# A change to a kernel

A Trainium2 kernel in raw Bass. Each change is traced through the code before it is run; then its result is given, and at the end why.

## The inputs

From the reference program:

~~~python
D_MODEL = 1024
BATCH = 1
SEQ = 256
DEPTH = 1
DEC_BATCH = 1
DEC_SEQ = 512
PAST_LEN = 128
GLA_HEADS = 4
GLA_DK = 64
GLA_DV = 128
GLA_GATE_RANK = 16
GLA_TAU = 16.0
GLA_CHUNK = 64
DIFF_HEADS = 4
DIFF_DH = 64
DIFF_DV = 2 * DIFF_DH
Q_BLOCK = 128
ROPE_THETA = 10000.0
N_EXPERTS = 16
EC_FACTOR = 2
D_EXPERT = 2 * D_MODEL
RMS_EPS = 1e-6
GLA_QK = GLA_HEADS * GLA_DK
GLA_V = GLA_HEADS * GLA_DV
DIFF_QK = DIFF_HEADS * 2 * DIFF_DH
DIFF_V = DIFF_HEADS * DIFF_DV
MIX_WIDTH = GLA_V + DIFF_V
IN_SIZES = (GLA_QK, GLA_QK, GLA_V, GLA_V, GLA_GATE_RANK, GLA_GATE_RANK, DIFF_QK, DIFF_QK, DIFF_V)
IN_WIDTH = sum(IN_SIZES)
kernel_name = "hymba_gla_diffattn_ec_moe_encoder"
_drawn_inputs = setup_inputs
def setup_inputs(seed: int = 0) -> dict:
    key = jax.random.key(seed)
    ks = jax.random.split(key, 24)
    f32 = jnp.float32
    nrm = lambda k, shape, scale: jax.random.normal(k, shape, f32) * scale
    gain = lambda k, n: 1.0 + 0.01 * jax.random.normal(k, (DEPTH, n), f32)
    return {
        "x_prompt": jax.random.normal(ks[0], (BATCH, SEQ, D_MODEL), f32),
        "x_sample": jax.random.normal(ks[1], (DEC_BATCH, DEC_SEQ, D_MODEL), f32),
        "norm1_g": gain(ks[2], D_MODEL),
        "w_in": nrm(ks[3], (DEPTH, D_MODEL, IN_WIDTH), D_MODEL ** -0.5),
        "gla_wg_f": nrm(ks[4], (DEPTH, GLA_GATE_RANK, GLA_QK), GLA_GATE_RANK ** -0.5),
        "gla_bg_f": nrm(ks[5], (DEPTH, GLA_QK), 0.1),
        "gla_wg_b": nrm(ks[6], (DEPTH, GLA_GATE_RANK, GLA_QK), GLA_GATE_RANK ** -0.5),
        "gla_bg_b": nrm(ks[7], (DEPTH, GLA_QK), 0.1),
        "gla_norm_g": gain(ks[8], GLA_DV),
        "qk_norm_q": gain(ks[9], DIFF_DH),
        "qk_norm_k": gain(ks[10], DIFF_DH),
        "lambda_q1": nrm(ks[11], (DEPTH, DIFF_DH), 0.1),
        "lambda_k1": nrm(ks[12], (DEPTH, DIFF_DH), 0.1),
        "lambda_q2": nrm(ks[13], (DEPTH, DIFF_DH), 0.1),
        "lambda_k2": nrm(ks[14], (DEPTH, DIFF_DH), 0.1),
        "diff_norm_g": gain(ks[15], DIFF_DV),
        "w_out": nrm(ks[16], (DEPTH, MIX_WIDTH, D_MODEL), MIX_WIDTH ** -0.5),
        "norm2_g": gain(ks[17], D_MODEL),
        "w_router": nrm(ks[18], (DEPTH, D_MODEL, N_EXPERTS), D_MODEL ** -0.5),
        "w_gate": nrm(ks[19], (DEPTH, N_EXPERTS, D_MODEL, D_EXPERT), D_MODEL ** -0.5),
        "w_up": nrm(ks[20], (DEPTH, N_EXPERTS, D_MODEL, D_EXPERT), D_MODEL ** -0.5),
        "w_down": nrm(ks[21], (DEPTH, N_EXPERTS, D_EXPERT, D_MODEL), D_EXPERT ** -0.5),
    }
def setup_inputs(seed=0):
    import zlib
    import numpy as np
    out = dict(_drawn_inputs(seed))
    spreads = {}
    factors = {'norm1_g': 3.751,
     'gla_bg_f': 3.957,
     'gla_bg_b': 3.818,
     'gla_norm_g': 28.106,
     'qk_norm_q': 5.307,
     'qk_norm_k': 6.133,
     'lambda_k2': 2.758,
     'diff_norm_g': 97.638,
     'norm2_g': 17.052}
    for name, (base, spread) in spreads.items():
        noise = np.random.default_rng([zlib.crc32(name.encode()), seed]).standard_normal(out[name].shape)
        drawn = base * np.exp(spread * noise) if base else spread * noise
        out[name] = __import__('jax').numpy.asarray(drawn.astype(out[name].dtype))
    for name, factor in factors.items():
        out[name] = (out[name] * factor).astype(out[name].dtype)
    return out
~~~

## The kernel

This version passes the check below. Parts that the changes do not touch are left out, as marked.

~~~python
from contextlib import ExitStack
import numpy as np
import concourse.bass as bass
from concourse import mybir
from concourse.alu_op_type import AluOpType as ALU
ACT = mybir.ActivationFunctionType
F32 = mybir.dt.float32
F32R = mybir.dt.float32r
U32 = mybir.dt.uint32
AX_X = mybir.AxisListType.X
P = 128
D = 1024
KD = D // P
T_PROMPT, T_SAMPLE = 256, 512
TOK = T_PROMPT + T_SAMPLE
NT = TOK // P
GROUPS = ((0, 2), (2, 4))
HEADS = 4
DK, DV = 64, 128
# ... lines 20 to 22 left out
SL = 512
C_QK, C_V, C_OG, C_LR = 0, 512, 1024, 1536
C_DQ, C_DK, C_DV = 1568, 2080, 2592
SLICES = (C_QK, C_V, C_DQ, C_OG, C_DK, C_DV)
FIRST = 2
BODY = 4 * NT
ORDER = (2, 3, 4, 5, 0, 1)
POS = {t: p for p, t in enumerate(ORDER)}
FILL = {1: [("unit", 0, 0)], 3: [("unit", 1, 0)],
        5: [("turn", 2, 0)], 6: [("turn", 3, 0)], 7: [("half", 2, 0)], 8: [("half", 3, 0)], 9: [("turn", 4, 0)],
# ... lines 33 to 40 stand in the diff
LAST_BANK = {(0, 0): 4, (0, 1): 5, (1, 0): 6, (1, 1): 1}
EPS = 1e-6
TAU = 16.0
LAM_INIT = 0.2
NE = 16
FE = 2 * D
CAP_P, CAP_S = 2 * T_PROMPT // NE, 2 * T_SAMPLE // NE
CAP = CAP_P + CAP_S
# ... lines 49 to 60 left out
def tile_at(i):
    return ORDER[i % NT] if i >= BODY - NT else i % NT
def roped_at(i):
    h, t = i // NT, i % NT
    v0 = h // 2 * NT
    if h % 2 == 0:
        return {3: (v0,), 4: (v0 + 1,), 5: (v0 + 2,)}.get(t, ())
    return {1: (v0 + 3, v0 + 4), 2: (v0 + 5,)}.get(t, ())
# ... lines 69 to 91 left out
class Chain:
    def __init__(self, eng, sem):
        self.eng, self.sem, self.n, self.base = eng, sem, 0, 0
# ... lines 95 to 99 left out
    def link(self, ins):
        self.mark(ins)
        self.own()
def build(nc, a, y_prompt, y_sample, h2_prompt, h2_sample):
    ctx = ExitStack()
    with ctx:
        def sb(name, shape, dt=F32):
            return ctx.enter_context(nc.sbuf_tensor(name, shape, dt))
        def sem(name):
            return ctx.enter_context(nc.semaphore(name))
        ps = ctx.enter_context(nc.psum_tensor("ps", [P, 8, 512], F32))
# ... lines 111 to 119 left out
        slice_raw = [at(f"slice_raw{j}", 16384 * (j + 1), [P, KD, SL]) for j in range(2)]
# ... lines 121 to 142 left out
        X = at("X", 139264, [P, NT, D])
# ... lines 144 to 173 left out
        ident = at("ident", 220160, [P, P])
# ... lines 175 to 192 left out
        topv = tabf[0:GR, 0:CAP_S]
        topi = tabf[0:GR, 64:64 + CAP_S].bitcast(U32)
        valr = tabf[0:CAP_S, 128:128 + CAP_S]
        idxr = tabf[0:CAP_S, 192:192 + CAP_S]
# ... lines 197 to 202 left out
        cand = at("cand", 211360, [P, 2 * CAP_S])
# ... lines 204 to 209 left out
        s_first, s_const = sem("gain_and_identity_loaded"), sem("constants_loaded")
        s_wrg, s_cand, s_clear, s_wr, s_eps, s_zero = sem("router_scaled"), sem("candidates_ready"), sem("tables_cleared"), sem("router_loaded"), sem("epsilon_written"), sem("states_cleared")
# ... lines 212 to 217 stand in the diff
        s_woh, s_wol = sem("w_out_high_part"), sem("w_out_low_part")
        s_late = sem("late_constants_loaded")
        s_dve, s_act, s_pool = sem("dve_step"), sem("act_step"), sem("pool_step")
# ... lines 221 to 234 left out
        s_s, s_mx, s_p, s_w, s_wt, s_wtc, s_pv, s_pvc = (sem(n) for n in
# ... lines 236 to 243 left out
        s_mt, s_mta, s_mtd, s_op, s_x1 = (sem(n) for n in
            ("mix_turned", "mixT_from_act", "mixT_from_dve", "out_projected", "residual_added"))
        s_rt2, s_hn2, s_tr2, s_h2a, s_h2d = (sem(n) for n in
# ... lines 247 to 250 left out
        s_vals = sem("top_values_listed")
        s_top, s_topT, s_route = sem("top_ready"), sem("top_turned"), sem("routes_ready")
# ... lines 253 to 302 left out
        def turn_bank(t):
            return fill_bank(("dturn", t, 0)) if ("dturn", t, 0) in FILLED else 0
        def diff_bank(t, f):
            x = ("dhalf", t, f)
# ... lines 307 to 317 left out
        def fill_read(x):
            p = POS[x[1]]
            return {"unit": (s_free_a, n_free_a - NT + 1 + p), "turn": (s_mla, p + 1), "dturn": (s_mtd, p + 1), "dhalf": (s_x1, 2 * p + x[2] + 1),
                    "half": (s_xa, HALVES.index(x) + 1 if x in HALVES else 0)}[x[0]]
        ATT = [(g, h, t) for g in (1, 0) for t in range(GROUPS[g][1]) for h in range(HEADS)]
        block = ctx.enter_context(nc.Block())
        @block.sync
        def _(sp):
            def load_rows(t):
                src = a["x_prompt"][0] if t < 2 else a["x_sample"][0]
                r = t if t < 2 else t - 2
                sp.dma_start(X[:, t, :], src[r * P:(r + 1) * P, :]).then_inc(s_x[t], 16)
            def load_slice(n):
                src = a["w_in"][0][:, SLICES[n]:SLICES[n] + SL].rearrange("(k p) n -> p k n", p=P)
# ... lines 332 to 338 stand in the diff
                         .rearrange("(k p) n -> p k n", p=P)).then_inc(s_wlr, 16)
            load_slice(1)
            with nc.allow_non_contiguous_dma(reason="256 gate biases, one a partition and head"):
                sp.dma_start(bg[0:DK, :], a["gla_bg_f"][0].rearrange("(h d) -> d h", d=DK)).then_inc(s_const, 16)
                sp.dma_start(bg[DK:P, :], a["gla_bg_b"][0].rearrange("(h d) -> d h", d=DK)).then_inc(s_const, 16)
            sp.dma_start(tabs[:].rearrange("p a b c -> p (a b c)"), a["rot"]).then_inc(s_const, 16)
            sp.dma_start(scanm[:], a["scan_mask"]).then_inc(s_const, 16)
            sp.dma_start(pmask[:].rearrange("p a b -> p (a b)"), a["pair_mask"]).then_inc(s_const, 16)
            with nc.allow_non_contiguous_dma(reason="two gains a partition"):
                sp.dma_start(ogc[:, 0:1], a["gla_norm_g"].rearrange("o p -> p o")).then_inc(s_const, 16)
                sp.dma_start(ogc[:, 1:2], a["diff_norm_g"].rearrange("o p -> p o")).then_inc(s_const, 16)
            for m, name in enumerate(("lambda_q1", "lambda_k1", "lambda_q2", "lambda_k2")):
                sp.dma_start(lamv[:, m, :], a[name][0:1, :].broadcast_to([P, DK])).then_inc(s_const, 16)
            for m, name in ((0, "qk_norm_q"), (2, "qk_norm_k")):
                sp.dma_start(gains[:, m, :], a[name][0:1, :].broadcast_to([P, DK])).then_inc(s_const, 16)
                for lo, hi in ((0, 32), (32, 0)):
                    sp.dma_start(gains[:, m + 1, lo:lo + 32], a[name][0:1, hi:hi + 32].broadcast_to([P, 32]))\
                        .then_inc(s_const, 16)
            for n in range(2, len(SLICES)):
                sp.wait_ge(s_unit, slice_end(n - 2))
                load_slice(n)
            def load_w_out(f):
                sp.dma_start(slice_raw[f][:], a["w_out"][0][:, f * SL:(f + 1) * SL]
                             .rearrange("(k p) n -> p k n", p=P)).then_inc(s_wout[f], 16)
            sp.wait_ge(s_unit, slice_end(len(SLICES) - 2))
            load_w_out(0)
            for t in ORDER[:4]:
                sp.wait_ge(s_unit, unit_of("tok", len(SLICES) - 1, t) + 1)
                load_rows(t)
            sp.wait_ge(s_unit, len(UNITS))
            load_w_out(1)
            for t in ORDER[4:]:
                load_rows(t)
            sp.dma_start(gnorm2[:], a["norm2_g"][0:1, :].broadcast_to([P, D])).then_inc(s_late, 16)
            sp.wait_ge(s_s, 1)
            sp.dma_start(wr[:], a["w_router"][0].rearrange("(k p) e -> p k e", p=P)).then_inc(s_wr, 16)
            with nc.allow_non_contiguous_dma(reason="1024 gains, eight a partition"):
                sp.dma_start(gcol[:], a["norm2_g"][0].rearrange("(k p) -> p k", p=P)).then_inc(s_wr, 16)
            def load_tile(n):
# ... lines 378 to 381 left out
                src = a[{"g": "w_gate", "u": "w_up", "d": "w_down"}[kind]][0][e, rows, cols]
                sp.dma_start(raw[:, n % RAW, :].rearrange("p (k c) -> p k c", k=2 if kind == "d" else 4),
                             src.rearrange("(k p) c -> p k c", p=P)).then_inc(s_land[n % RAW], 16)
            sp.wait_ge(s_mixa, NT)
            load_tile(5)
            sp.wait_ge(s_s, len(ATT))
            load_tile(6)
            load_tile(7)
            sp.wait_ge(s_pv, len(ATT))
            for n in range(3):
                load_tile(n)
            def store_rows(t):
                dst = y_prompt[0] if t < 2 else y_sample[0]
                r = t if t < 2 else t - 2
                sp.wait_ge(s_x1, 2 * (POS[t] + 1))
                sp.dma_start(dst[r * P:(r + 1) * P, :], X[:, t, :]).then_inc(s_out, 16)
            def store_h2(t):
                p = POS[t]
                sp.wait_ge(s_hn2, p + 1)
                rows = h2_prompt[t * P:(t + 1) * P, :] if t < 2 else h2_sample[(t - 2) * P:(t - 1) * P, :]
                sp.dma_start(rows, hn[:, p % 2, :]).then_inc(s_h2w[p % 2], 16)
# ... lines 403 to 405 left out
            sp.wait_ge(s_mt, NT)
# ... lines 407 to 411 left out
            for n in range(RAW, NTI):
                sp.wait_ge(s_wl, n - RAW + 1)
                load_tile(n)
            sp.wait_ge(s_out, 16 * NT)
            sp.wait_ge(s_add, 32 * NE)
            for b in range(2):
                sp.wait_ge(s_h2w[b], 16 * (NT // 2))
        @block.gpsimd
        def _(pool):
            ch = Chain(pool, s_pool)
# ... lines 422 to 468 left out
            def gather_sample(e):
                pool.indirect_dma_start(out=XE[0:CAP_S, :], out_offset=None, in_=h2_sample,
                                        in_offset=bass.IndirectOffsetOnAxis(ap=sidx[0:CAP_S, e:e + 1], axis=0))\
                    .then_inc(s_gat, 16)
            def gather_prompt(e):
                pool.indirect_dma_start(out=XE[CAP_S:CAP, :], out_offset=None, in_=h2_prompt,
# ... lines 475 to 480 left out
            def add_rows(e):
# ... lines 482 to 486 left out
                pool.indirect_dma_start(out=y_sample[0],
                                        out_offset=bass.IndirectOffsetOnAxis(ap=sidx[0:CAP_S, e:e + 1], axis=0),
                                        in_=Ys[e % 2][0:CAP_S, :], in_offset=None, compute_op=ALU.add)\
# ... lines 490 to 494 left out
            pool.wait_ge(s_clear, 2)
# ... lines 496 to 501 stand in the diff
            for j in range(2):
# ... lines 503 to 522 left out
        def _(pe):
            def bank(b):
                return ps[:, b, :]
            def turn_norm(t):
# ... lines 527 to 529 left out
                for k in range(KD):
                    mm = pe.transpose(ps[:, 4 + 2 * (t % 2) + k // 4, (k % 4) * P:(k % 4 + 1) * P],
                                      hn[:, t % 2, k * P:(k + 1) * P], ident[:])
# ... lines 533 to 640 left out
            pe.transpose(ps[:, 2, 0:KD], grow[:], ident[0:KD, 0:KD]).then_inc(s_gt, 1)
# ... lines 642 to 682 left out
            def fill(x):
# ... lines 684 to 688 left out
                if kind == "unit":
                    unit("tok", len(SLICES) - 1, t)
                elif kind == "turn":
                    pe.wait_ge(s_mixa, POS[t] + 1)
                    for k in range(4):
                        mm = pe.transpose(ps[:, bank_, k * P:(k + 1) * P], OA[:, k, t, :], ident[:])
                    mm.then_inc(s_mta_a, 1)
                elif kind == "dturn":
                    diff_turned(t)
                elif kind == "dhalf":
# ... lines 699 to 701 left out
            def gla_half(t, f, bank_, last):
                pe.wait_ge(s_mla, POS[t] + 1)
# ... lines 704 to 709 left out
            def diff_turned(t):
                pe.wait_ge(s_mix, POS[t] + 1)
                for k in range(4):
                    mm = pe.transpose(ps[:, turn_bank(t), k * P:(k + 1) * P], OD[:, t, k * P:(k + 1) * P], ident[:])
                mm.then_inc(s_mt, 1)
            def diff_half(v, f, first=4):
                pe.wait_ge(s_mtd, POS[v] + 1)
                for k in range(4, KD):
                    pe.wait_ge(s_woh, KD * f + k + 1)
                    pe.wait_ge(s_wol, KD * f + k + 1)
# ... lines 720 to 725 stand in the diff
                    t0, n = GROUPS[g]
                    if i >= 2:
                        pe.wait_ge(s_p, 2 * (i - 1))
# ... lines 729 to 734 left out
                if i < len(ATT):
                    for x in FILL.get(i, ()):
                        fill(x)
                if 3 <= i < len(ATT) + 3:
                    v = i - 3
                    n = GROUPS[ATT[v][0]][1]
# ... lines 741 to 744 left out
                        pe.wait_ge(s_wtc, v)
                    for k in range(n):
# ... lines 747 to 752 stand in the diff
                if i >= 4:
                    v = i - 4
                    g, h, t = ATT[v]
# ... lines 756 to 758 left out
                        pe.wait_ge(s_pvc, v)
                    for k in range(n):
# ... lines 761 to 776 stand in the diff
                    pe.wait_ge(s_wrg, 1)
                for k in range(KD):
                    if k % 4 == 0:
                        pe.wait_ge(s_h2d if k else s_h2a, p + 1)
# ... lines 781 to 791 stand in the diff
            router_logits(3)
            rows_turned(5)
            router_logits(4)
            pe.wait_ge(s_pvc, len(ATT))
            gla_half(0, 1, LAST_BANK[0, 1], None)
            router_logits(5)
# ... lines 798 to 801 left out
            for j in range(2):
                mm = pe.transpose(ps[0:GR, 7, (2 + j) * P:(3 + j) * P], afft[:, j].rearrange("p g e -> p (g e)"), ident[:])
            mm.then_inc(s_afT, 1)
            gla_half(1, 1, LAST_BANK[1, 1], None)
            pe.wait_ge(s_mtd, POS[0] + 1)
# ... lines 807 to 809 left out
            diff_half(1, 0, None)
            rows_turned(0)
# ... lines 812 to 822 stand in the diff
            mm.then_inc(s_afT, 1)
            def keep_busy(n):
# ... lines 825 to 831 stand in the diff
                    pe.wait_ge(s_gat, 32 * (e + 1))
                elif e >= 1:
                    pe.wait_ge(s_xtl, 2 * e + 1)
                for k in range(4 * half, 4 * half + 4):
                    mm = pe.transpose(ps[:, rows_bank(e, half), (k % 4) * CAP:(k % 4 + 1) * CAP],
                                      XE[0:CAP, k * P:(k + 1) * P], ident[0:CAP, 0:CAP])
# ... lines 838 to 910 left out
        def _(act):
            ch = Chain(act, s_act)
            act.preload_act_table_set("sqrt_and_others")
            act.dma_start(ident[:], a["ident"]).then_inc(s_first, 16)
            act.dma_start(grow[:], a["norm1_g"][0].rearrange("(k p) -> k p", p=P)).then_inc(s_first, 16)
            def root(out, sums, done):
                act.activation(out, sums, ACT.Sqrt, scale=1.0 / D, bias=eps[:, 0:1]).then_inc(done, 1)
# ... lines 918 to 932 stand in the diff
            def copy_unit(kind, s, t):
                u = unit_of(kind, s, t)
                b = unit_bank(u)
                act.wait_ge(s_unit, u + 1)
                if kind == "qk":
                    t0, n = (0, T_PROMPT) if t == 0 else (T_PROMPT, T_SAMPLE)
                    dst, sc = (Q, DK ** -0.5) if s < 2 else (K, 1.0)
                    for half in range(2):
                        h = 2 * (s % 2) + half
                        src = ps[half * DK:(half + 1) * DK, b, 0:n]
                        act.mul(dst[0:DK, h, t0:t0 + n], src, sc)
                        last = act.mul(dst[DK:P, h, t0:t0 + n], src, sc)
                elif kind == "lr":
                    t0, n = (0, T_PROMPT) if t == 0 else (T_PROMPT, T_SAMPLE)
                    last = act.copy(lrT[:, t0:t0 + n], ps[0:4 * RANK, b, 0:n])
                elif kind == "rope":
# ... lines 949 to 976 left out
            def softplus(h):
# ... lines 978 to 987 left out
                ch.link(act.activation(zT2[:], zT2[:], ACT.Exp, scale=-1.0))
                act.activation(zT2[:], zT2[:], ACT.Ln, bias=1.0).then_inc(s_sp, 1)
            def factors(h):
# ... lines 991 to 993 left out
                ch.mark(act.activation(qtil[:], zT1[:], ACT.Exp, scale=1.0 / TAU))
# ... lines 995 to 1013 left out
            def wout_high_part(f, k):
                act.wait_ge(s_wout[f], 16)
                act.mul(wout_high[f][:, k, :], slice_raw[f][:, k, :], ogc[:, k // 4:k // 4 + 1]).then_inc(s_woh, 1)
            act.wait_ge(s_eps, 1)
            norm_root(0)
            norm_root(1)
# ... lines 1020 to 1028 stand in the diff
            act.wait_ge(s_lrg, 1)
            act.copy(wlrh, wlr[:]).then_inc(s_lrh, 1)
            for c in range(4):
                norm_turned(c + 2)
                copy_unit("qk", c, 0)
            copy_unit("lr", 0, 0)
            for c in range(4):
                if c == 3:
                    high_parts(1)
# ... lines 1038 to 1041 left out
            for t in range(NT):
                if t == NT - 1:
                    high_parts(2)
# ... lines 1045 to 1050 left out
            for i in range(BODY):
                h, t = i // NT, i % NT
                turning = t == NT - 1 and h + 1 < HEADS
                if turning:
                    high_parts(FIRST + h + 1)
# ... lines 1056 to 1093 left out
            def diff_root(t):
                act.wait_ge(s_pvc, 4 * (POS[t] + 1))
                ch.link(act.activation(roots[:, t, 4:8], hsums[:, t, 4:8], ACT.Ln, scale=1.0 / DV, bias=eps[:, 0:1]))
                act.activation(roots[:, t, 4:8], roots[:, t, 4:8], ACT.Exp, scale=-0.5).then_inc(s_rtd, 1)
            def diff_high(t):
                act.wait_ge(s_mt, POS[t] + 1)
# ... lines 1100 to 1102 left out
            def gla_turned(t):
                x = ("turn", t, 0)
                act.wait_ge(s_mta_a, POS[t] + 1)
                act.copy(MTh[:, :, t * P:(t + 1) * P], ps[:, fill_bank(x), :].rearrange("p (k c) -> p k c", k=4))\
                    .then_inc(s_mha, 1)
            for i in range(len(ATT) + 4):
                if i < len(ATT):
# ... lines 1110 to 1114 left out
                    for m in range(2):
                        act.activation(prob[i % 3][:, m, 0:n], ps[:, 2 * (i % 2) + m, 0:n], ACT.Exp,
                                       bias=st[:, 56 + 2 * (i % 2) + m:57 + 2 * (i % 2) + m],
                                       accum_out=st[:, 60 + 2 * (i % 2) + m:61 + 2 * (i % 2) + m]).then_inc(s_p, 1)
# ... lines 1119 to 1126 left out
                if 3 <= i < len(ATT) + 3:
                    v = i - 3
                    n = GROUPS[ATT[v][0]][1]
# ... lines 1130 to 1134 left out
                if i >= 4:
                    v = i - 4
                    g, h, t = ATT[v]
# ... lines 1138 to 1142 left out
                for x in FILL.get(i, ()):
                    if x[0] == "dturn":
                        diff_high(x[1])
                if i - 1 in (1, 3):
                    copy_unit("tok", len(SLICES) - 1, ORDER[4] if i == 2 else ORDER[5])
                if i == 0:
                    gla_roots()
                for x in FILL.get(i + 1, ()):
                    if x[0] == "turn":
                        gla_turned(x[1])
                for k in HALF_LOWS.get(i + 1, ()):
# ... lines 1154 to 1160 stand in the diff
            def rows_root(v):
# ... lines 1162 to 1168 stand in the diff
            def h2_copied(v, f):
                p = POS[v]
                act.wait_ge(s_tr2, 2 * p + f + 1)
                if p >= 2:
                    act.wait_ge(s_lg, p - 1)
                act.copy(h2T[p % 2][:, 4 * f:4 * f + 4, :], ps[:, 2 + f, :].rearrange("p (k c) -> p k c", k=4))\
                    .then_inc(s_h2d if f else s_h2a, 1)
# ... lines 1176 to 1193 stand in the diff
                if n >= CONV:
                    act.wait_ge(s_used, n - CONV + 1)
# ... lines 1196 to 1200 left out
            def gated(e):
# ... lines 1202 to 1204 left out
                for half in range(2):
                    c = slice(half * 512, (half + 1) * 512)
                    act.mul(Ys[e % 2][0:CAP_S, c], ps[0:CAP_S, 4 + half, :], gate[0:CAP_S, e:e + 1])
                    act.mul(Yp[e % 2][0:CAP_P, c], ps[CAP_S:CAP, 4 + half, :], gate[CAP_S:CAP, e:e + 1])\
# ... lines 1209 to 1236 left out
            act.mul(Ys[e % 2][0:CAP_S, 0:512], ps[0:CAP_S, 4, :], gate[0:CAP_S, e:e + 1])
            act.mul(Yp[e % 2][0:CAP_P, 0:512], ps[CAP_S:CAP, 4, :], gate[CAP_S:CAP, e:e + 1]).then_inc(s_y, 1)
            act.wait_ge(*tile_used("d", NQ - 1))
            act.mul(Yp[e % 2][0:CAP_P, 512:D], ps[CAP_S:CAP, 5, :], gate[CAP_S:CAP, e:e + 1]).then_inc(s_y, 1)
        @block.vector
        def _(dve):
            ch = Chain(dve, s_dve)
            def low_parts(n, steps=range(KD)):
                for k in steps:
                    dve.wait_ge(s_wih, KD * n + k + 1)
                    dve.scalar_tensor_tensor(slice_low[n % 2][:, k, :], slice_raw[n % 2][:, k, :], gcol1[:, k:k + 1],
                                             wih[:, k, :].bitcast(F32), ALU.mult, ALU.subtract).then_inc(s_wil, 1)
            def normed(t):
                dve.wait_ge(s_rt1, t + 1)
                ch.link(dve.reciprocal(st[:, 16 + t:17 + t], st[:, 16 + t:17 + t]))
                if t >= 2:
# ... lines 1253 to 1260 stand in the diff
                                      HTh[:, 4 * f:4 * f + 4, t * P:(t + 1) * P].bitcast(F32),
                                      ALU.subtract).then_inc(s_ht_d, 1)
# ... lines 1263 to 1274 left out
            def sums(h):
                dve.wait_ge(s_sp, h + 1)
                dve.wait_ge(s_zb, 2 * h + 2)
                ch.link(dve.tensor_tensor(zT2[:], zT1[:], zT2[:], ALU.subtract))
# ... lines 1279 to 1301 left out
            def mask(h, g):
# ... lines 1303 to 1306 left out
                for d in range(2):
                    src = ps[:, (6 if g == 0 else 4) + d, 0:n * P]
# ... lines 1309 to 1338 left out
            def inverse_roots(v):
# ... lines 1340 to 1342 left out
                ch.link(dve.scalar_tensor_tensor(work, sums, DK * EPS, root, ALU.add, ALU.mult))
                ch.link(dve.scalar_tensor_tensor(work, work, -0.5 / DK, root, ALU.mult, ALU.mult))
# ... lines 1345 to 1355 left out
            def gla_squares(h):
                dve.wait_ge(s_oc, 2 * (h + 1))
                ch.link(dve.tensor_tensor(squareA[:], OA[:, h].rearrange("p t c -> p (t c)"),
# ... lines 1359 to 1362 left out
            def wout_low_part(f, k):
                dve.wait_ge(s_woh, KD * f + k + 1)
                dve.scalar_tensor_tensor(wout_low[f][:, k, :], slice_raw[f][:, k, :], ogc[:, k // 4:k // 4 + 1],
                                         wout_high[f][:, k, :].bitcast(F32), ALU.mult, ALU.subtract)\
# ... lines 1367 to 1375 stand in the diff
            dve.tensor_tensor(wlr[:], wlr[:], gcol1.unsqueeze(2).broadcast_to([P, KD, 2 * RANK]), ALU.mult)\
                .then_inc(s_lrg, 1)
            norm_low(2)
            normed(4)
            norm_low(3)
            normed(5)
            norm_low(4)
            dve.wait_ge(s_lrh, 1)
            dve.tensor_tensor(wlrl, wlr[:], wlrh.bitcast(F32), ALU.subtract).then_inc(s_lrl, 1)
            norm_low(5)
            low_parts(1)
# ... lines 1387 to 1393 left out
            ch.mark(dve.tensor_tensor_reduce(lamv[:, 0, :], lamv[:, 0, :], lamv[:, 1, :], 1.0, 0.0,
# ... lines 1395 to 1399 left out
            ch.link(dve.tensor_tensor(nlam[:, 0:1], nlam[:, 3:4], nlam[:, 2:3], ALU.subtract))
            ch.mark(dve.tensor_scalar(nlam[:, 0:1], nlam[:, 0:1], -LAM_INIT, None, ALU.add))
# ... lines 1402 to 1465 left out
            def gla_turned_low(t):
                dve.wait_ge(s_mha, POS[t] + 1)
                dve.tensor_tensor(MTl[:, t, :, :], ps[:, fill_bank(("turn", t, 0)), :]
                                  .rearrange("p (k c) -> p k c", k=4),
                                  MTh[:, :, t * P:(t + 1) * P].bitcast(F32), ALU.subtract).then_inc(s_mla, 1)
            def gla_half_added(x):
# ... lines 1472 to 1474 left out
                dst = X[:, t, f * 512:(f + 1) * 512]
                dve.tensor_tensor(dst, dst, ps[:, fill_bank(x), :], ALU.add).then_inc(s_xa, 1)
            def diff_mixed(t):
                dve.wait_ge(s_rtd, POS[t] + 1)
# ... lines 1479 to 1482 left out
            def diff_low(t):
                dve.wait_ge(s_mta, POS[t] + 1)
                dve.tensor_tensor(MTl[:, t, :, :], ps[:, turn_bank(t), :].rearrange("p (k c) -> p k c", k=4),
                                  MTh[:, :, t * P:(t + 1) * P].bitcast(F32), ALU.subtract).then_inc(s_mtd, 1)
            def diff_half_added(v, f):
                dve.wait_ge(s_op, 2 * POS[v] + f + 1)
                dve.wait_ge(s_x[v], 32)
                x = X[:, v, f * 512:(f + 1) * 512]
                dve.tensor_tensor(x, x, ps[:, diff_bank(v, f), :], ALU.add).then_inc(s_x1, 1)
            def beside(i):
# ... lines 1493 to 1495 left out
                for x in FILL.get(i + 2, ()):
                    if x[0] == "turn":
                        gla_mixed(x[1])
                for x in FILL.get(i, ()):
                    if x[0] == "turn":
# ... lines 1501 to 1508 stand in the diff
                for k in HALF_LOWS.get(i, ()):
# ... lines 1510 to 1514 left out
                if i >= 10 and (i - 10) % 4 == 0:
                    diff_mixed(ORDER[(i - 10) // 4])
            for i in range(len(ATT) + 2):
                if i < len(ATT):
                    n = GROUPS[ATT[i][0]][1] * P
                    b = 2 * (i % 2)
                    dve.wait_ge(s_s, i + 1)
                    if i >= 2:
                        dve.wait_ge(s_p, 2 * (i - 1))
                    dve.tensor_reduce(st[:, 56 + b:58 + b], ps[:, b:b + 2, 0:n], AX_X, ALU.max, negate=True)\
                        .then_inc(s_mx, 1)
                if 1 <= i <= len(ATT):
                    v = i - 1
                    b = 2 * (v % 2)
                    dve.wait_ge(s_p, 2 * v + 2)
                    if v >= 2:
                        dve.wait_ge(s_w, v - 1)
                    ch.link(dve.reciprocal(st[:, 160 + b:162 + b], st[:, 60 + b:62 + b]))
                    dve.tensor_tensor(st[:, 164 + b:165 + b], st[:, 161 + b:162 + b], nlam[:, 0:1],
                                      ALU.mult).then_inc(s_c, 1)
                if i >= 2:
                    v = i - 2
                    n = GROUPS[ATT[v][0]][1] * P
# ... lines 1538 to 1544 left out
            def rows_normed(v):
                p = POS[v]
                r = roots2[:, root_place(v):root_place(v) + 1]
                if p < 4:
                    dve.wait_ge(s_rt2, p + 1)
                    ch.link(dve.reciprocal(r, st[:, 16 + v:17 + v]))
# ... lines 1551 to 1554 left out
                dve.scalar_tensor_tensor(hn[:, p % 2, :], X[:, v, :], r, gnorm2[:],
                                         ALU.mult, ALU.mult).then_inc(s_hn2, 1)
            def root_refined(v):
                dve.wait_ge(s_rt2, POS[v] + 1)
# ... lines 1559 to 1561 left out
            def h2_copied(v):
                p = POS[v]
                dve.wait_ge(s_tr2, 2 * p + 2)
                if p >= 2:
                    dve.wait_ge(s_lg, p - 1)
                dve.tensor_copy(h2T[p % 2][:, 4:8, :], ps[:, 3, :].rearrange("p (k c) -> p k c", k=4)).then_inc(s_h2d, 1)
# ... lines 1568 to 1570 left out
            def affinity_shifted(part, lg, root, stat, n):
                shape = list(part.shape)
                ch.link(dve.tensor_tensor(part, lg, root.broadcast_to(shape), ALU.mult))
                ch.link(dve.tensor_reduce(stat, part, AX_X, ALU.max))
                dve.tensor_tensor(part, part, stat.unsqueeze(len(shape) - 1).broadcast_to(shape), ALU.subtract)\
                    .then_inc(s_lmx, 1)
            def affinity_scaled(part, stat, n):
                shape = list(part.shape)
                dve.wait_ge(s_lex, n)
                ch.link(dve.tensor_reduce(stat, part, AX_X, ALU.add))
# ... lines 1581 to 1590 stand in the diff
            rows_normed(3)
            h2_copied(5)
# ... lines 1593 to 1601 left out
            def top_eight(rows, c, values, n, more):
                dve.max(topv[rows, c:c + 8], values).then_inc(s_top, 1)
                dve.wait_ge(s_top, n)
                ch.link(dve.max_index(topi[rows, c:c + 8], topv[rows, c:c + 8], values))
                if more:
                    ch.link(dve.match_replace(aff[rows, :], topv[rows, c:c + 8], values, -1.0))
            both = slice(0, CAP_S)
            dve.wait_ge(s_afT, 1)
            for c in range(0, CAP_S, 8):
                top_eight(both, c, ps[both, 7, 2 * P:4 * P] if c == 0 else aff[both, :], c // 8 + 1, c + 8 < CAP_S)
                if c == 8:
                    diff_low(1)
                elif c == 16:
                    diff_half_added(0, 0)
                elif c == 24:
                    diff_half_added(0, 1)
                elif c == 32:
                    root_refined(0)
                    rows_normed(0)
                elif c == 40:
# ... lines 1622 to 1627 stand in the diff
            prompt = afft[:, :, 2, 0:NE]
            dve.wait_ge(s_lg, NT)
            affinity_shifted(prompt, logit[:, :, 2, 0:NE], root_of[:, :, 2].unsqueeze(2), stat_of[:, :, 2], 2)
            rows_normed(1)
            affinity_scaled(prompt, stat_of[:, :, 2], 2)
            first, second = slice(0, NE), slice(32, 32 + NE)
            val, idx = cand[:, 0:CAP_S], cand[:, CAP_S:2 * CAP_S]
            n = CAP_S
            dve.wait_ge(s_topT, 1)
            ch.link(dve.tensor_copy(cand[0:n, :], ps[0:n, 7, 2 * P:3 * P]))
            ch.mark(dve.tensor_tensor(take[0:n, :], val[0:n, first], val[0:n, second], ALU.is_ge))
            ch.link(dve.scalar_tensor_tensor(shift[0:n, :], idx[0:n, first], -float(2 * P), idx[0:n, second],
                                             ALU.add, ALU.subtract))
            ch.link(dve.tensor_tensor(shift[0:n, :], shift[0:n, :], take[0:n, :], ALU.mult))
            dve.scalar_tensor_tensor(sidx[0:n, :], idx[0:n, second], float(2 * P), shift[0:n, :],
                                     ALU.add, ALU.add).then_inc(s_route, 1)
            ch.mark(dve.tensor_tensor(gate[0:n, 0:NE], val[0:n, first], val[0:n, second], ALU.max))
            rest = slice(CAP_S, GR)
            dve.wait_ge(s_afT, 2)
            for c in range(0, CAP_P, 8):
                top_eight(rest, c, ps[rest, 2, 0:2 * P] if c == 0 else aff[rest, :], CAP_S // 8 + c // 8 + 1, c + 8 < CAP_P)
# ... lines 1649 to 1726 left out
~~~

## The check

Each version is built for the chip and then run in the instruction-level simulator with its race detector on. The run must end, and the outputs must be finite and agree with the reference within bounds. A version can fail by a data race, a semaphore race, a deadlock, NaN or inf, wrong values, a read of memory that it has not written, or a refusal by the build. The simulator fills memory that was never written with NaN and refuses most reads of bytes that still belong to an earlier tile. The race detector takes semaphore waits and drains, with what follows from them, as order. Queue order serves between TensorE's matmuls and transposes, except in the row-tile case below; on another engine it does not order a compute instruction's write after an earlier compute instruction's read, whatever the distance. It also counts as data races, when nothing orders them, two engines on one PSUM bank and 32-partition quadrant, reads included; two matmuls from different row tiles of one tiling mode into one bank and quadrant; and two Pool instructions in which different Q7 cores both read or both write the same 16 partitions, the cores being counted from each operand's start partition. A wait on an engine's compute instruction covers its earlier compute instructions. Most reads of SBUF or PSUM bytes last written under another tensor's name are refused, padding included.

## Change 1, to the kernel above

~~~diff
--- before.py
+++ after.py
@@ -33,8 +33,8 @@
         10: [("turn", 5, 0)], 11: [("half", 4, 0)], 12: [("half", 2, 1)], 13: [("half", 3, 1), ("dturn", 2, 0)],
         14: [("half", 5, 0)], 15: [("half", 4, 1)], 16: [("half", 5, 1)], 17: [("dturn", 3, 0), ("dhalf", 2, 0)],
         18: [("dhalf", 2, 1)], 19: [("dturn", 4, 0), ("dhalf", 3, 0)], 20: [("dhalf", 3, 1)], 21: [("dhalf", 4, 0)],
-        22: [("dhalf", 4, 1)], 23: [("turn", 0, 0), ("dturn", 5, 0)], 24: [("turn", 1, 0)], 25: [("dhalf", 5, 0)],
-        26: [("dhalf", 5, 1)]}
+        22: [("dhalf", 4, 1), ("turn", 0, 0)], 23: [("dturn", 5, 0)], 24: [("dhalf", 5, 0)], 25: [("dhalf", 5, 1)],
+        26: [("turn", 1, 0)]}
 STEP = {x: i for i, xs in FILL.items() for x in xs}
 HALF_LOWS = {8: (0,), 9: (1,), 10: (2,), 11: (3,), 12: (4,), 13: (5,), 14: (6,), 15: (7,)}
 LAST_HALVES = ((0, 0), (0, 1), (1, 0), (1, 1))
@@ -212,6 +212,7 @@
         s_gt, s_gcol, s_lrg = sem("norm1_gains_turned"), sem("norm1_gains_copied"), sem("lowrank_weights_scaled")
         s_wlr, s_wg = sem("lowrank_weights_loaded"), sem("gate_weights_loaded")
         s_win = [sem(f"projection_slice_loaded{i}") for i in range(2)]
+        s_win0 = [sem(f"first_slice_part_loaded{i}") for i in range(KD // 2)]
         s_wih, s_wil = sem("slice_high_part"), sem("slice_low_part")
         s_lrh, s_lrl = sem("lowrank_high_part"), sem("lowrank_low_part")
         s_wout = [sem(f"w_out_half_loaded{i}") for i in range(2)]
@@ -332,7 +333,9 @@
                 sp.dma_start(slice_raw[n % 2][:], src).then_inc(s_win[n % 2], 16)
             load_rows(0)
             load_rows(1)
-            load_slice(0)
+            for j in range(KD // 2):
+                src = a["w_in"][0][2 * j * P:2 * (j + 1) * P, SLICES[0]:SLICES[0] + SL].rearrange("(k p) n -> p k n", p=P)
+                sp.dma_start(slice_raw[0][:, 2 * j:2 * j + 2, :], src).then_inc(s_win0[j], 16)
             for t in range(2, NT):
                 load_rows(t)
             sp.dma_start(wlr[:], a["w_in"][0][:, C_LR:C_LR + 2 * RANK]
@@ -496,6 +499,7 @@
             pool.wait_ge(s_top, CAP_S // 8)
             pool.tensor_copy(valr[0:NE, :], topv[0:NE, :])
             pool.tensor_copy(valr[32:32 + NE, :], topv[32:32 + NE, ::-1]).then_inc(s_vals, 1)
+            pool.wait_ge(s_vals, 1)
             pool.wait_ge(s_lg, NT)
             pool.memset(XTh[0][:, :, CAP:P].bitcast(F32), 0.0)
             pool.memset(XTl[0][:, :, CAP:P].bitcast(F32), 0.0)
@@ -720,6 +724,18 @@
                     mm = three(ps[:, diff_bank(v, f), :], MTh[:, k - 4, v * P:(v + 1) * P], MTl[:, v, k - 4, :],
                                wout_high[f][:, k, :], wout_low[f][:, k, :], k, first, KD - 1)
                 mm.then_inc(s_op, 1)
+            def rows_turned(v):
+                p = POS[v]
+                if p == 0:
+                    pe.wait_ge(s_p, 2 * len(ATT))
+                for f in range(2):
+                    pe.wait_ge(s_x1, 2 * p + f + 1)
+                    if p >= 1:
+                        pe.wait_ge(s_h2d if f else s_h2a, p)
+                    for k in range(4):
+                        mm = pe.transpose(ps[:, 2 + f, k * P:(k + 1) * P],
+                                          X[:, v, (4 * f + k) * P:(4 * f + k + 1) * P], ident[:])
+                    mm.then_inc(s_tr2, 1)
             for i in range(len(ATT) + 4):
                 if i < len(ATT):
                     g, h, t = ATT[i]
@@ -747,6 +763,8 @@
                         mm = pe.transpose(ps[:, 4, k * P:(k + 1) * P],
                                           wmix[v % 2][:, k * P:(k + 1) * P], ident[:])
                     mm.then_inc(s_wt, 1)
+                if i == len(ATT) + 3:
+                    rows_turned(2)
                 if i >= len(ATT):
                     for x in FILL.get(i, ()):
                         fill(x)
@@ -761,16 +779,6 @@
                         mm = pe.matmul(ps[:, 5, 0:DV], wT[v % 2][:, k, :],
                                        VD[:, t0 + k, h * DV:(h + 1) * DV], start=(k == 0), stop=(k == n - 1))
                     mm.then_inc(s_pv, 1)
-            def rows_turned(v):
-                p = POS[v]
-                for f in range(2):
-                    pe.wait_ge(s_x1, 2 * p + f + 1)
-                    if p >= 1:
-                        pe.wait_ge(s_h2d if f else s_h2a, p)
-                    for k in range(4):
-                        mm = pe.transpose(ps[:, 2 + f, k * P:(k + 1) * P],
-                                          X[:, v, (4 * f + k) * P:(4 * f + k + 1) * P], ident[:])
-                    mm.then_inc(s_tr2, 1)
             def router_logits(v):
                 c, p = logit_column(v), POS[v]
                 if p == 0:
@@ -781,11 +789,9 @@
                     mm = pe.matmul(ps[:, 7, c:c + NE], h2T[p % 2][:, k, :], wr[:, k, :],
                                    start=(k == 0), stop=(k == KD - 1))
                 mm.then_inc(s_lg, 1)
-            pe.wait_ge(s_p, 2 * len(ATT))
-            rows_turned(2)
-            rows_turned(3)
             pe.wait_ge(s_wtc, len(ATT))
             gla_half(0, 0, LAST_BANK[0, 0], None)
+            rows_turned(3)
             pe.wait_ge(*fill_read(last_in_bank(7)))
             router_logits(2)
             rows_turned(4)
@@ -812,11 +818,11 @@
             router_logits(0)
             diff_half(1, 1, None)
             rows_turned(1)
+            router_logits(1)
             pe.wait_ge(s_vals, 1)
             pe.transpose(ps[0:CAP_S, 7, 2 * P:2 * P + CAP_S], valr, ident[0:CAP_S, 0:CAP_S])
             pe.wait_ge(s_cand, 1)
             pe.transpose(ps[0:CAP_S, 7, 2 * P + CAP_S:3 * P], idxr, ident[0:CAP_S, 0:CAP_S]).then_inc(s_topT, 1)
-            router_logits(1)
             pe.wait_ge(s_aff, 2)
             for j in range(2):
                 mm = pe.transpose(ps[0:GR, 2, j * P:(j + 1) * P], afft[:, j].rearrange("p g e -> p (g e)"), ident[:])
@@ -825,7 +831,7 @@
                 for _ in range(n):
                     pe.matmul(ps[:, 0, :], wh[:, 0, 0:P], wh[:, 0, 0:512], start=True, stop=True)
             pe.wait_ge(s_wh, 1)
-            keep_busy(46)
+            keep_busy(34)
             pe.wait_ge(s_tables, 1)
             def turn_rows(e, half):
                 if half == 0:
@@ -918,15 +924,18 @@
             def high_parts(n, steps=range(KD)):
                 if n >= 1:
                     act.wait_ge(s_unit, slice_end(n - 1))
-                act.wait_ge(s_win[n % 2], 16 * (n // 2 + 1))
+                if n >= 1:
+                    act.wait_ge(s_win[n % 2], 16 * (n // 2 + n % 2))
                 for k in steps:
+                    if n == 0:
+                        act.wait_ge(s_win0[k // 2], 16)
                     act.mul(wih[:, k, :], slice_raw[n % 2][:, k, :], gcol1[:, k:k + 1]).then_inc(s_wih, 1)
             def norm_root(t):
                 act.wait_ge(s_x[t], 16)
                 ch.link(act.activation(junk1[:], X[:, t, :], ACT.Square, accum_out=st[:, t:t + 1]))
                 root(st[:, 16 + t:17 + t], st[:, t:t + 1], s_rt1)
-            def norm_turned(t):
-                for f in range(2):
+            def norm_turned(t, halves=(0, 1)):
+                for f in halves:
                     act.wait_ge(s_tr1, 2 * t + f + 1)
                     act.copy(HTh[:, 4 * f:4 * f + 4, t * P:(t + 1) * P],
                              ps[:, 4 + 2 * (t % 2) + f, :].rearrange("p (k c) -> p k c", k=4)).then_inc(s_ht_a, 1)
@@ -1020,9 +1029,14 @@
             act.wait_ge(s_gt, 1)
             act.copy(gcol1, ps[:, 2, 0:KD]).then_inc(s_gcol, 1)
             act.wait_ge(s_gcol, 1)
-            norm_turned(0)
-            norm_turned(1)
-            high_parts(0)
+            high_parts(0, (0,))
+            norm_turned(0, (0,))
+            norm_turned(0, (1,))
+            high_parts(0, (1,))
+            norm_turned(1, (0,))
+            high_parts(0, (2,))
+            norm_turned(1, (1,))
+            high_parts(0, range(3, KD))
             for t in range(2, NT):
                 norm_root(t)
             act.preload_act_table_set("natural_log_exp_and_others")
@@ -1154,7 +1168,6 @@
                     wout_high_part(1, k)
                 if i >= 8 and i % 4 == 0:
                     diff_root(ORDER[(i - 8) // 4])
-            diff_root(ORDER[NT - 1])
             def rows_squared(v):
                 act.wait_ge(s_x1, 2 * (POS[v] + 1))
                 ch.link(act.activation(junk[:], X[:, v, :], ACT.Square, accum_out=st[:, v:v + 1]))
@@ -1162,7 +1175,6 @@
                 rows_squared(v)
                 root(st[:, 16 + v:17 + v], st[:, v:v + 1], s_rt2)
             def rows_inverse_root(v):
-                rows_squared(v)
                 r = st[:, 32 + root_place(v):33 + root_place(v)]
                 ch.link(act.activation(r, st[:, v:v + 1], ACT.Ln, scale=1.0 / D, bias=eps[:, 0:1]))
                 act.activation(r, r, ACT.Exp, scale=-0.5).then_inc(s_rt2, 1)
@@ -1176,18 +1188,24 @@
             def affinity_exp(part, n):
                 act.wait_ge(s_lmx, n)
                 act.activation(part, part, ACT.Exp).then_inc(s_lex, 1)
+            h2_copied(2, 0)
+            diff_root(ORDER[NT - 1])
             act.preload_act_table_set("sqrt_and_others")
-            for v in ORDER[:4]:
+            rows_root(2)
+            for v in ORDER[1:4]:
                 h2_copied(v, 0)
                 rows_root(v)
             act.preload_act_table_set("natural_log_exp_and_others")
             diff_high(0)
             affinity_exp(afft[:, :, 0:2, 0:NE], 1)
             diff_high(1)
-            for v in ORDER[4:]:
-                rows_inverse_root(v)
-                h2_copied(v, 0)
-                h2_copied(v, 1)
+            rows_squared(0)
+            h2_copied(0, 0)
+            h2_copied(0, 1)
+            rows_inverse_root(0)
+            rows_squared(1)
+            h2_copied(1, 0)
+            rows_inverse_root(1)
             affinity_exp(afft[:, :, 2, 0:NE], 2)
             def split(n):
                 act.wait_ge(s_land[n % RAW], 16 * (n // RAW + 1))
@@ -1253,8 +1271,8 @@
                     dve.wait_ge(s_tr1, 2 * (t - 1))
                 dve.tensor_scalar(hn[:, t % 2, :], X[:, t, :], st[:, 16 + t:17 + t], None, ALU.mult)\
                     .then_inc(s_hn1, 1)
-            def norm_low(t):
-                for f in range(2):
+            def norm_low(t, halves=(0, 1)):
+                for f in halves:
                     dve.wait_ge(s_ht_a, 2 * t + f + 1)
                     dve.tensor_tensor(HTl[:, t, 4 * f:4 * f + 4, :],
                                       ps[:, 4 + 2 * (t % 2) + f, :].rearrange("p (k c) -> p k c", k=4),
@@ -1367,9 +1385,13 @@
                     .then_inc(s_wol, 1)
             normed(0)
             normed(1)
+            low_parts(0, (0,))
             norm_low(0)
-            norm_low(1)
-            low_parts(0)
+            low_parts(0, (1,))
+            norm_low(1, (0,))
+            low_parts(0, (2,))
+            norm_low(1, (1,))
+            low_parts(0, range(3, KD))
             normed(2)
             normed(3)
             dve.wait_ge(s_wlr, 16)
@@ -1501,8 +1523,7 @@
                         gla_turned_low(x[1])
                     elif x[0] == "half":
                         gla_half_added(x)
-                for x in FILL.get(i - 1, ()):
-                    if x[0] == "dturn":
+                    elif x[0] == "dturn":
                         diff_low(x[1])
                     elif x[0] == "dhalf":
                         diff_half_added(x[1], x[2])
@@ -1581,10 +1602,9 @@
                 ch.link(dve.reciprocal(stat, stat))
                 dve.tensor_tensor(part, part, stat.unsqueeze(len(shape) - 1).broadcast_to(shape), ALU.mult)\
                     .then_inc(s_aff, 1)
+            h2_copied(2)
+            gla_turned_low(1)
             diff_mixed(0)
-            diff_half_added(5, 0)
-            h2_copied(2)
-            diff_half_added(5, 1)
             h2_copied(3)
             rows_normed(2)
             h2_copied(4)
@@ -1622,6 +1642,7 @@
                     diff_half_added(1, 0)
                 elif c == 48:
                     diff_half_added(1, 1)
+            h2_copied(1)
             ch.mark(dve.tensor_copy(idxr[0:NE, :], topi[0:NE, :]))
             dve.tensor_copy(idxr[32:32 + NE, :], topi[32:32 + NE, ::-1]).then_inc(s_cand, 1)
             root_refined(1)
~~~

### Trace

1. Hunks, in order.
 - FILL steps 22 to 26: `turn 0` moves from 23 to 22, `dturn 5` stands alone at 23, `dhalf 5` moves to 24 and 25, `turn 1` moves to 26.
 - New semaphores `s_win0[0..3]`.
 - Sync: slice 0 arrives as four DMAs into `slice_raw[0]`.
 - Pool: `wait_ge(s_vals, 1)` after its own copies.
 - PE: `rows_turned` is defined earlier, with `s_p` inside it. `rows_turned(2)` moves to i = 27 (banks 2, 3), and `rows_turned(3)` goes after `gla_half(0, 0)`.
 - PE tail: `router_logits(1)` (bank 7) moves ahead of the `valr` and `idxr` transposes (bank 7). `keep_busy` drops to 34.
 - ACT: `high_parts` waits, halves in `norm_turned`, interleaved opening, reordered tail; `h2_copied(1, 1)` is dropped.
 - DVE: halves in `norm_low`, interleaved opening, `diff_low` and `diff_half_added` one step earlier, `h2_copied(2)` and `gla_turned_low(1)` after the loop, `h2_copied(1)` added.

2. Slice counts. `s_win[0]` now receives slices 2 and 4 (16, 32), and `s_win[1]` receives 1, 3, 5 (16, 32, 48). `16 * (n // 2 + n % 2)` gives n=1: 16, n=2: 16, n=3: 32, n=4: 32, n=5: 48. All match. For n=0, `s_win0[k // 2]` covers rows 2j and 2j+1, and each semaphore has one DMA, so a full 16 means landed, as the Trainium skill's DMA page states. DVE reads the same bytes behind `s_wih`, which follows ACT's wait. The columns are `SLICES[0]` for both forms. Closed.

3. Opening interleave: can ACT and DVE wait on each other? ACT order is wih 1, ht_a 1, ht_a 2, wih 2, ht_a 3, wih 3, ht_a 4, wih 4 to 8. DVE waits for wih 1, ht_a 1, ht_a 2, wih 2, ht_a 3, wih 3, ht_a 4, then the rest. The sequences agree. `normed(0)` and `normed(1)` still precede, so PE's transposes have their inputs. `gcol1` is written before `act.wait_ge(s_gcol, 1)`, and DVE sees it through `s_wih`. Closed.

4. FILL with the DVE reads moved from i-1 to i. `len(ATT)` is 24.
 - At 23, PE's `dturn 5` needs `s_mix` 4, from `diff_mixed(5)` in `beside(22)`. ACT's `diff_high(5)` runs in its own i = 23, and then DVE's `diff_low(5)` waits for it in `beside(23)`.
 - ACT's i = 23 needs the DVE reduction of 23, which the DVE loop issues first, and PE work on v = 20 and 19, whose DVE inputs are older. No cycle appears in the printed lines.
 - At 24, `dhalf(5, 0)` needs `s_mtd` 4, supplied by `beside(23)`. At 25, `dhalf(5, 1)` is added in `beside(25)`, the last DVE trip.
 - `turn 1` at 26: `gla_mixed(1)` comes at DVE i = 24, and `gla_turned_low(1)` after the loop.
 - ACT's `gla_turned(1)` is reached at its i = 25 through `FILL.get(i + 1)`; it waits on PE's i = 26 fill. PE's i = 26 first needs `wT` transposes of v = 23, whose `s_w` 24 comes from DVE i = 25, and PE's own waits on ACT's earlier copies of v = 22 and below. Lines 741 to 744 and 756 to 758 are partly left out, but the printed `s_wtc, v` and `s_pvc, v` decide: at i = 26, before the fill, only the v = 23 transpose waits stand. Its left-out guard may demand an earlier `s_wtc` (v = 21 or 22), made by ACT at i = 24 or 25 before `gla_turned`. Closed as far as printed.
 - `fill_bank` is left out. The count of fills is unchanged, and `fill_read` names the reader of each kind.

5. `rows_turned(2)` at i = 27 writes banks 2 and 3. The last scores there are i = 23, and `pe.wait_ge(s_p, 2 * len(ATT))` sits inside for p = 0. The exponentials follow the reductions through `st` bias, so both readers are done. `s_x1` 1 and 2 came long before. It now precedes the `s_pv` matmul of v = 23, so DVE's `h2_copied(2)` may write `h2T[0]` before that matmul. Whether `h2T` shares bytes with anything that matmul reads stands in left-out address lines, so nothing is concluded.

6. `h2_copied(1)` on DVE with `s_h2d` raised by two engines. Counts 1 to 4 are DVE, 5 is ACT (v = 0), 6 is DVE (v = 1). DVE's sixth waits `s_tr2` 12, which PE raises only after `pe.wait_ge(s_h2d, 5)` in `rows_turned(1)`. ACT's fifth waits for `s_tr2` 10, raised after PE waited for 4. Every increment is therefore ordered.
 Deadlock there: `rows_turned(1)` needs `s_x1` 11 and 12, supplied at c = 40 and 48 before `h2_copied(1)`. `diff_half(1, 1)` follows `router_logits(0)`, which needs ACT's two copies of v = 0, placed before `rows_squared(1)`. At c = 32 `root_refined(0)` needs `s_rt2` 5, and ACT's preceding copies need `rows_turned(0)`, for which `s_x1` 10 came at c = 24. It moves on.

7. The tail order on PE. Now:
 `rows_turned(1)`, `router_logits(1)` ending in `mm.then_inc(s_lg, 1)` (value 6), `pe.wait_ge(s_vals, 1)`, transpose of `valr` into `ps[0:CAP_S, 7, 2 * P:2 * P + CAP_S]`, `pe.wait_ge(s_cand, 1)`, transpose of `idxr` into the same bank, `s_topT`.
 DVE: `tensor_copy(idxr[32:...]).then_inc(s_cand, 1)`, `root_refined(1)`, `dve.wait_ge(s_lg, NT)`, then `affinity_shifted(prompt, logit[:, :, 2, 0:NE], ...)`, whose first instruction reads `lg`.
 Is `lg` in bank 7? `router_logits` writes `ps[:, 7, c:c + NE]`. The definition of `logit` is left out, but DVE reads it straight behind `s_lg` with no copy between, so it is a view of that bank.

8. Does anything order that read against the two transposes? Before, `router_logits(1)` came after both, so `s_lg` 6 covered all PE writes to bank 7. Now `s_lg` 6 is raised before either. `s_cand` releases the `idxr` transpose while DVE goes on to `root_refined(1)`, whose printed wait is `s_rt2` 6, an ACT increment made without waiting for these transposes. `dve.wait_ge(s_topT, 1)` stands only after `affinity_scaled`. In the other direction PE waits for `s_vals` and `s_cand`, both earlier than the DVE read; `s_aff` 2 comes after both transposes.
 So PE writes partitions 0 to 63 of bank 7 (quadrants 0 and 1) while DVE may read all partitions of bank 7. Columns differ, but the Trainium skill's PSUM page says a collision is by bank and quadrant, whatever the address, and the check counts it as a data race.

9. The other tail reads. DVE's `top_eight` reads of bank 7 at c = 0 precede c = 24, and `router_logits(0)` follows `s_x1` 10, so those close. The Pool `s_vals` wait is met by Pool's own preceding copy, and its `s_lg` 6 now comes earlier on PE, so no hang. `keep_busy(34)` only shortens repeated writes to bank 0.

10. Weighing. Load counts, both interleaves, the fill schedule and the shared `s_h2d` close. The unordered pair in step 8 does not: the `idxr` (and `valr`) transposes into bank 7 against DVE's read of the prompt logits, on every schedule without a semaphore path. The remaining doubt is the left-out definition of `logit`. The forecast is a data race by PSUM bank.

Verdict before the run: it fails with a data race (chance of passing: 7 in 100).

### Result

The version failed with a data race.

~~~text
PsumBankConflict: PSUM bank conflict (core 0): DVE READ(ps) and the earlier PE WRITE(ps) both use PSUM bank 7, partitions 0-31, and nothing orders them: the earlier instruction is PE instruction #1885 and engine DVE is only synchronized with PE instructions through #1883.
Prior Instruction I-3863 :  PE Matmult wait:S[candidates_ready]>=1 out=[dt.float32@ps_set+3904:[[4096, 64], [1, 64]]] in=[dt.float32@ident_114_set:[[128, 64], [1, 64]], dt.float32@tabf_137_set+192:[[384, 64], [1, 64]]] start_tensor_calc=True stop_tensor_calc=True is_transpose=True tile_size=(64, 64) tile_position=(0, 0)  update:S[top_turned]++1
Current Instruction I-13309 : DVE TensorTensor wait:S[router_logits]>=6 out=[dt.float32@afft_138_set+64:[[192, 128], [96, 2], [1, 16]]] in=[dt.float32@ps_set+3648:[[4096, 128], [96, 2], [1, 16]], dt.float32@st_116_set+34:[[192, 128], [3, 2], [0, 16]]] op=AluOpType.mult  update:S[dve_step]++1
~~~

## Trying a fix

Step 8 found it: PE's write is the `idxr` transpose behind `s_cand` 1, and DVE's read behind `s_lg` 6 is `affinity_shifted(prompt, ...)`. Moving both list transposes and their `cand` reader to bank 3 removes the conflict and keeps `router_logits(1)` early.

~~~diff
--- before.py
+++ after.py
@@ -821,7 +821,7 @@
             router_logits(1)
             pe.wait_ge(s_vals, 1)
-            pe.transpose(ps[0:CAP_S, 7, 2 * P:2 * P + CAP_S], valr, ident[0:CAP_S, 0:CAP_S])
+            pe.transpose(ps[0:CAP_S, 3, 2 * P:2 * P + CAP_S], valr, ident[0:CAP_S, 0:CAP_S])
             pe.wait_ge(s_cand, 1)
-            pe.transpose(ps[0:CAP_S, 7, 2 * P + CAP_S:3 * P], idxr, ident[0:CAP_S, 0:CAP_S]).then_inc(s_topT, 1)
+            pe.transpose(ps[0:CAP_S, 3, 2 * P + CAP_S:3 * P], idxr, ident[0:CAP_S, 0:CAP_S]).then_inc(s_topT, 1)
             pe.wait_ge(s_aff, 2)
             for j in range(2):
@@ -1656,5 +1656,5 @@
             n = CAP_S
             dve.wait_ge(s_topT, 1)
-            ch.link(dve.tensor_copy(cand[0:n, :], ps[0:n, 7, 2 * P:3 * P]))
+            ch.link(dve.tensor_copy(cand[0:n, :], ps[0:n, 3, 2 * P:3 * P]))
             ch.mark(dve.tensor_tensor(take[0:n, :], val[0:n, first], val[0:n, second], ALU.is_ge))
             ch.link(dve.scalar_tensor_tensor(shift[0:n, :], idx[0:n, first], -float(2 * P), idx[0:n, second],
~~~

Bank 3 was last filled by `rows_turned(1)`; `router_logits(1)` waits for its reader through `s_h2d` 6 before the transposes start. `s_topT` orders the `cand` copy after them. The `afft` transposes behind `s_aff` 2 use bank 2, and expert rows likely follow `s_route` through the gathers. No wait is added, so no new deadlock. A left-out user of bank 3, or a Pool memset that the earlier `s_lg` 6 releases too soon, remains the doubt. Chance of passing: 86 in 100.

The patched version passed the check.

The run confirms that, in the simulator, no conflict is left between the list transposes and DVE's read of the prompt logits; the patched version was not run on a chip. Moving the transposes and their reader cures the fault. It adds no wait and keeps `router_logits(1)` early, and until the `cand` copy the lists take up bank 3 in quadrants 0 and 1. The forecast's remark on the expert rows is a guess at left-out lines, marked there as likely.

## Why change 1 failed

The deciding rule, from the check's statement, is that two engines on one PSUM bank and quadrant need order, reads included, whatever the columns. Before the change `router_logits(1)` came after both list transposes, so DVE's wait for `s_lg` 6 covered them.

A chip would be exposed too: the Trainium skill's PSUM page says that an overlapping collision on trn2 raises `PSUM_COLLISION` and that colliding reads mostly return wrong data.

The trace in hindsight. Steps 7 and 8 decided it and hold. The count of partitions in step 8 includes the quadrant that the message names.

Steps 4, 5 and 7 rested in part on left-out lines: `fill_bank` and the guards, the `h2T` addresses, and `logit`. The message settles that `logit` is in bank 7. The patched version's pass shows no fault from the other two in the simulator. No second fault was named.

To carry over. When a matmul group that signals a reader on another engine is moved ahead of other TensorE writes to the same PSUM bank and quadrant, check whether some wait still puts the reader after those writes, or those writes after the reader, even where the columns are disjoint.
